# A change to a kernel

A Trainium2 kernel in raw Bass for eight cores. Each change is traced through the code before it is run; then its result is given, and at the end why.

## The inputs

From the reference program:

~~~python
D_MODEL = 1024
BATCH = 16
SEQ = 2048
DEPTH = 2
DEC_BATCH = 128
DEC_SEQ = 8
HEAD_DIM = 64
N_HEADS = D_MODEL // 128
KV_HEADS = N_HEADS // 4
Q_W = N_HEADS * HEAD_DIM
KV_W = KV_HEADS * HEAD_DIM
WINDOW = 128
CHUNK = 128
GM_GROUPS = 4
GM_W = D_MODEL // 2
GM_GW = GM_W // GM_GROUPS
SC_W = D_MODEL // 2
CONV_W = 3
D_FF = 2816
N_BRANCH = 3
IN_COLS = Q_W + 2 * KV_W + 2 * GM_W + 3 * SC_W
ALPHA = (2.0 * DEPTH) ** 0.25
BETA = (8.0 * DEPTH) ** -0.25
LN_EPS = 1e-5
def setup_inputs(seed: int = 0) -> dict:
    key = jax.random.key(seed)
    ks = iter(jax.random.split(key, 32))
    def nrm(shape, scale):
        return jax.random.normal(next(ks), shape, jnp.float32) * scale
    L, D = DEPTH, D_MODEL
    return {
        "x_prompt": nrm((BATCH, SEQ, D), 1.0),
        "x_sample": nrm((DEC_BATCH, DEC_SEQ, D), 1.0),
        "cache_k_win": nrm((L, DEC_BATCH, WINDOW, KV_HEADS, HEAD_DIM), 1.0),
        "cache_v_win": nrm((L, DEC_BATCH, WINDOW, KV_HEADS, HEAD_DIM), 1.0),
        "state_mixconv": nrm((L, DEC_BATCH, CONV_W - 1, SC_W), 1.0),
        "state_ffnconv": nrm((L, DEC_BATCH, CONV_W - 1, 2 * D_FF), 1.0),
        "w_in": nrm((L, D, IN_COLS), D ** -0.5),
        "w_gate": nrm((L, D, N_BRANCH * D), D ** -0.5),
        "b_gate": nrm((L, N_BRANCH * D), 0.1),
        "gmlp_ln_g": 1.0 + nrm((L, GM_W), 0.1),
        "gmlp_ln_b": nrm((L, GM_W), 0.1),
        "gmlp_ws": nrm((L, GM_GROUPS, CHUNK, CHUNK), CHUNK ** -0.5),
        "gmlp_bs": 1.0 + nrm((L, GM_GROUPS, CHUNK), 0.1),
        "mixconv_w": nrm((L, CONV_W, SC_W), CONV_W ** -0.5),
        "attn_sinks": nrm((L, N_HEADS), 0.5),
        "p_attn": nrm((L, Q_W, D), BETA * Q_W ** -0.5),
        "p_gmlp": nrm((L, GM_W, D), BETA * GM_W ** -0.5),
        "p_conv": nrm((L, SC_W, D), BETA * SC_W ** -0.5),
        "w_o": nrm((L, D, D), BETA * D ** -0.5),
        "ln1_g": 1.0 + nrm((L, D), 0.1),
        "ln1_b": nrm((L, D), 0.1),
        "w_up": nrm((L, D, 2 * D_FF), D ** -0.5),
        "ffn_conv_w": nrm((L, CONV_W, 2 * D_FF), CONV_W ** -0.5),
        "ffn_conv_b": nrm((L, 2 * D_FF), 0.02),
        "w_down": nrm((L, D_FF, D), BETA * D_FF ** -0.5),
        "ln2_g": 1.0 + nrm((L, D), 0.1),
        "ln2_b": nrm((L, D), 0.1),
    }
~~~

## The kernel

This version passes the check below. Parts that the changes do not touch are left out, as marked.

~~~python
import numpy as np
from contextlib import ExitStack
import concourse.bass as bass
import concourse.mybir as mybir
from concourse.bass_utils import run_bass_kernel_spmd
F32 = mybir.dt.float32
BF16 = mybir.dt.bfloat16
AF = mybir.ActivationFunctionType
ALU = mybir.AluOpType
D = 1024
DFF = 2816
NUP = 44
L = 2
# ... lines 14 to 18 left out
UP_PIECES = [[(0, 2), (2, 2), (4, 2), (6, 2), (8, 2), (10, 1)],
             [(11, 2), (13, 2), (15, 2), (17, 2), (19, 2), (21, 1)]]
# ... lines 21 to 28 left out
    def inc(self, *event):
        self.n += self.step
        assert not self.final or self.table[event] == self.n, event
        self.table[event] = self.n
        return self.sem, self.step
    def after(self, *event):
        if self.final:
            return self.sem, self.table[event]
        return self.sem, self.step
# ... lines 38 to 45 left out
    def wait_ge(self, sem, value):
        if self.seen.get(sem.name, 0) < value:
            self.e.wait_ge(sem, value)
            self.seen[sem.name] = value
class Group:
    def __init__(self, gi, b, g, ngrp):
        self.gi, self.b, self.g = gi, b, g
        self.fold = gi == 0
        self.nt = 9 if self.fold else 8
        self.halves = [(0, 512), (512, 512)] + ([(1024, 128)] if self.fold else [])
        self.nh = len(self.halves)
        self.first = g == 0
        self.last = g == ngrp - 1
        assert not (self.fold and self.last)
        self.state_tile = 8 if self.fold else 7 if self.last else None
        self.state_out = self.state_tile is not None
    def half_of(self, t):
        return t // 4
def mixer_steps(nt):
# ... lines 65 to 83 left out
    while proj or att:
        two = nt == 9 and proj and proj[0][0] == 'gu'
        if proj:
            out.append(proj.pop(0))
# ... lines 88 to 103 stand in the diff
    hs = range(3 if nt == 9 else 2)
    late = [(j, which, h) for h in hs[1:] for j in range(4) for which in 'ag'] if hf == 0 else []
    out = late + [(j, which, h) for j in range(11 if hf else 4, hf * 11 + 10) for which in 'ag' for h in hs]
# ... lines 107 to 118 stand in the diff
    return [early(i) for i in range(8)] + up_rest(nt, hf)
class Prog:
    def __init__(self, nseq, seqlen, table, final):
        self.nseq, self.seqlen = nseq, seqlen
        self.ngrp = seqlen // 1024
# ... lines 124 to 126 left out
        self.groups = []
# ... lines 128 to 130 left out
    def declare(self):
# ... lines 132 to 162 left out
        self.scr = nc.dram_tensor("wscr", [L, N_PIECE, 128, SLOT_EL], BF16, kind="Internal").ap()
# ... lines 164 to 170 left out
        self.mcp = dout("mcp", [L, ns, 2, 512])
        self.fcp = dout("fcp", [L, ns, 2, 2 * DFF])
        self.kws = dout("kws", [L, 16, 128, 128])
        self.vws = dout("vws", [L, 16, 128, 128])
        self.mcs = dout("mcs", [L, 32, 512])
        self.fcs = dout("fcs", [L, 32, 2 * DFF])
        self.gvs = dout("gvs", [L, 128, 512])
    def alloc(self, es):
# ... lines 179 to 182 left out
        self.xT = sb("xT", [128, 8, 1152], BF16)
# ... lines 184 to 199 left out
        self.identf = sb("identf", [128, 128], F32)
        self.identb = sb("identb", [128, 128], BF16)
# ... lines 202 to 210 left out
        self.stg0 = sb("stg0", [128, 256], F32)
        self.stg1 = sb("stg1", [128, 512], F32)
        self.vaugc = sb("vaugc", [128, 16, 2, 65], BF16)
        self.pb = es.enter_context(nc.psum_tensor("pb", [128, 8, 512], F32))
        low = self.macc[:, 0:2, :].rearrange("p a b -> p (a b)").bitcast(BF16)
        high = self.macc[:, 2:4, :].rearrange("p a b -> p (a b)")
        self.kcT = low.rearrange("p (q s) -> p q s", q=16)
# ... lines 218 to 223 stand in the diff
        self.pe_done = count("pe_done")
        self.act_done = count("act_done")
        self.dve_done = count("dve_done")
# ... lines 227 to 229 left out
        self.wd_in = count("wd_in", 16)
        self.wd_saved = [count("wd_saved%d" % i, 16) for i in range(2)]
        self.const_in = count("const_in", 16)
# ... lines 233 to 239 stand in the diff
        self.gln_in = count("gln_in", 16)
        self.ln_in = count("ln_in", 16)
        self.k_cache_in = count("k_cache_in", 16)
# ... lines 243 to 249 left out
        self.st_out = [count("st_out%d" % i, 16) for i in range(2)]
    def make_pieces(self):
        self.pieces = []
        for grp in self.groups:
            for l in range(L):
                first = len(self.pieces)
                def add(parts, pe_event):
                    nel = max(off + k * n for (off, (k, n), _) in parts)
                    self.pieces.append(dict(parts=parts, l=l, pidx=len(self.pieces) - first, nel=nel,
                                            fresh=grp.gi == 0, pe_event=pe_event))
# ... lines 260 to 262 left out
                add(win(C_Q, 512), ('q', gi, l, 3, grp.nh - 1))
                add(win(C_K, 256), ('v', gi, l, grp.nt - 1))
# ... lines 265 to 271 stand in the diff
                    for i in range(3):
                        c0 = i * 1024 + dp * 256
# ... lines 274 to 276 left out
                for ch in range(2):
                    add([(0, (8, 512), self.w_o[l, :, ch * 512:(ch + 1) * 512].rearrange("(k p) c -> p k c", p=128))],
                        ('wo', gi, l, grp.nt - 1))
# ... lines 280 to 286 stand in the diff
                assert len(self.pieces) - first == N_PIECE
# ... lines 288 to 299 left out
    def x_bf16(self, n, t):
        i = (t % (4 if n else 5)) * 2
        return self.tb[:, i:i + 2, :].rearrange("p a b -> p (a b)")
    def sc_tile(self, c, h):
        return self.ffs[:, 4 + c % 2, :] if h == 2 else self.tf[:, 2 + (c % 2) * 2 + h, :]
# ... lines 305 to 311 stand in the diff
        return self.act_done.after(what, *ev)
# ... lines 313 to 317 left out
    def tensor(self, e):
        w = Waits(e)
        pe, act, dve, pool = self.pe_done, self.act_done, self.dve_done, self.pool_done
        xT, ar, pb = self.xT, self.ar, self.pb
        freed = [None] * 8
        used = [0]
        def take(reader, *tile, banks=1):
            used[0] += used[0] % banks
            b = used[0] % 8
            used[0] += banks
            for i in range(b, b + banks):
                if freed[i] is not None:
                    w.wait_ge(*freed[i])
                freed[i] = reader
            self.bank_of[tile] = b
            return pb[:, b, :] if banks == 1 else pb[:, b:b + 2, :].rearrange("p a b -> p (a b)")
        w.wait_ge(*pool.after('identf'))
        def params():
            for l in range(L):
# ... lines 337 to 341 left out
                e.transpose(p[:, 208:212], st[0:4, 256:384], self.identf[0:4, 0:4]).then_inc(*pe.inc('prm', l))
        def gmlp_prep(grp, l):
# ... lines 344 to 349 left out
            if grp.fold:
                w.wait_ge(*dve.after('gws_wide', gi, l))
                p = take(dve.after('wst_s', gi, l), 'wst_s', gi, l)
                for g in range(4):
# ... lines 354 to 360 stand in the diff
            for kc in range(8):
                r = e.matmul(p[:, 0:cols], lhsT=wv[:, kc, c0:c0 + 128], rhs=xT[:, kc, h0:h0 + cols],
# ... lines 363 to 380 left out
        def gmlp_block(grp, l, t):
# ... lines 382 to 385 left out
            u, c0 = 12 + t // 2, (t % 2) * 512
# ... lines 387 to 391 left out
        def cache_prep(grp, l):
            gi = grp.gi
            for q8 in range(2):
# ... lines 395 to 398 left out
                r.then_inc(*pe.inc('kcT', gi, l, q8))
# ... lines 400 to 404 left out
        def mixer(grp, l):
# ... lines 406 to 415 stand in the diff
                elif what == 'k':
# ... lines 417 to 430 left out
            for what, i in mixer_steps(nt):
# ... lines 432 to 447 left out
                elif what == 'sc':
                    w.wait_ge(*self.w_in_slot[n_sc % NSLOT].after(n_sc))
                    feature_major(grp, n_sc, self.wview(n_sc, 0, 8, 512), i * 128, 8, from_x, ('sc', gi, l, i),
                                  [act.after('sc', gi, l, i, h) for h in range(nh)])
                elif what == 'sh':
# ... lines 453 to 459 stand in the diff
                    token_major(ph, 512, grp.state_tile, self.wview(n_sh, 0, 8, 512)).then_inc(*pe.inc('mc', gi, l))
# ... lines 461 to 519 left out
        def sample_cached(grp, l):
# ... lines 521 to 524 left out
            for q in range(16):
                for gI in range(2):
                    col = ((q % 8) * 2 + gI) * 32
# ... lines 528 to 543 left out
        def sample_up(grp, l, j, which, k, wv):
            gi = grp.gi
            j0, nj = (UP_PIECES[0] + UP_PIECES[1])[k]
# ... lines 547 to 557 left out
        def merge(grp, l):
            gi, nt, nh = grp.gi, grp.nt, grp.nh
# ... lines 560 to 577 left out
        def wo(grp, l):
            gi, nt = grp.gi, grp.nt
            n = self.piece(gi, l, 19)
            w.wait_ge(*dve.after('merged', gi, l, 6, grp.nh - 1))
# ... lines 582 to 584 left out
            for t in range(nt):
                p = take(dve.after('x1', gi, l, t), 'wo', gi, l, t, banks=2)
                order = [(ch, kc) for ch in range(2) for kc in range(8)]
# ... lines 588 to 612 stand in the diff
                        token_major(p, nj * 128, grp.state_tile, wv).then_inc(*pe.inc('us', gi, l, j0, part))
            def down(p, hf, t, js):
                for ch in range(2):
                    for jl in js:
                        r = e.matmul(p[:, ch * 512:(ch + 1) * 512], lhsT=ar[:, 11 + jl, t * 128:(t + 1) * 128],
                                     rhs=ar[:, jl, ch * 512:(ch + 1) * 512], start=(jl == 0), stop=(jl == 10))
# ... lines 619 to 626 stand in the diff
                for t in range(nt):
                    p = take(dve.after('x2', gi, l, hf, t), 'dn', gi, l, hf, t, banks=2)
                    if t == 0:
                        w.wait_ge(*pool.after('h', gi, l, hf * 11 + 8, 0))
                        down(p, hf, t, range(9))
# ... lines 632 to 637 stand in the diff
                merge(grp, l)
                wo(grp, l)
                nxt = self.after_layer(grp, l)
# ... lines 641 to 649 left out
    def scalar(self, e):
# ... lines 651 to 653 left out
        def ps(*tile):
            return self.pb[:, self.bank_of.get(tile, 0), :]
# ... lines 656 to 664 left out
        def scale_x(grp, n, t):
            gi = grp.gi
            w.wait_ge(*dve.after('ln', gi, n, t, 'rstd'))
            if self.cast_on_vector(grp, n, t):
                w.wait_ge(*dve.after('xb', gi, n, t))
            e.activation(self.x_tok[:, t, :], self.x_tok[:, t, :], AF.Identity, bias=0.0, scale=self.lnst[:, t % 4, 15:16]).then_inc(
                *act.inc('ln', gi, n, t, 'scaled'))
        def cast_x(grp, n, t):
# ... lines 673 to 680 stand in the diff
            elif what == 's':
# ... lines 682 to 687 stand in the diff
                e.copy(ar[:, unit, h0:h0 + cols], ps(*ev, h)[:, 0:cols]).then_inc(*act.inc(*ev, h))
# ... lines 689 to 692 left out
        def mixer(grp, l):
            gi, nt = grp.gi, grp.nt
# ... lines 695 to 701 stand in the diff
                    w.wait_ge(*pe.after('q', gi, l, c, h))
                    e.copy(ar[:, c, h0:h0 + cols], ps('q', gi, l, c, h)[:, 0:cols]).then_inc(*act.inc('q', gi, l, c, h))
                elif what == 'k':
# ... lines 705 to 710 left out
                    e.copy(self.kT[:, 128 + h0:128 + h0 + cols], ps('k', gi, l, i)[:, 0:cols]).then_inc(*act.inc('k', gi, l, i))
# ... lines 712 to 721 left out
            for what, i in mixer_steps(nt):
                if what == 'gu':
                    evict(grp, 4 + i, 'gu', gi, l, i)
                elif what == 'gv':
                    root('gv', gi, l, i)
                    if i == 8:
                        w.wait_ge(*dve.after('gvn', gi, l, i))
                        e.copy(ar[:, 16, 0:512], self.ffs[:, 0:4, :].rearrange("p a b -> p (a b)")).then_inc(*act.inc('gvn', gi, l, i))
                elif what == 'sb':
                    evict(grp, 8 + i, 'sb', gi, l, i)
                elif what == 'sc':
                    w.wait_ge(*pe.after('sc', gi, l, i))
                    for h, (h0, cols) in enumerate(grp.halves):
# ... lines 735 to 741 stand in the diff
                elif what == 'score':
# ... lines 743 to 761 left out
                elif what == 's1':
                    w.wait_ge(*pe.after('pv0', gi, l))
                    for hq in range(2):
                        for gI in range(2):
                            src = ps('pv0', gi, l, hq)[0:65, 0:512].rearrange("p (q g h t) -> p q g h t", q=8, g=2, h=4)
# ... lines 767 to 797 left out
        def ffn(grp, l):
            gi, nt, nh = grp.gi, grp.nt, grp.nh
# ... lines 800 to 811 left out
            nxt = self.after_layer(grp, l)
            n_up = [0]
            def up(j, which, h):
                n_up[0] += 1
                h0, cols = grp.halves[h]
                col = j if which == 'a' else 22 + j
                w0, w1, w2 = (self.p_fcw(l, k, col) for k in range(3))
                w.wait_ge(*pe.after('up', gi, l, j, which, h))
                p = ps('up', gi, l, j, which, h)
                if j >= 3:
                    w.wait_ge(*pool.after('h', gi, l, j - 3, h))
                elif j == 2 and nxt:
                    w.wait_ge(*pe.after('wst_s' if nxt[0].fold else 'wst', nxt[0].gi, nxt[1]))
                e.activation(self.ff_slot(j, which, h)[:, 0:cols], p[:, 0:cols], AF.Identity,
                             bias=self.p_fcb(l, col), scale=w2).then_inc(*act.inc('tap2', gi, l, j, which, h))
                if h < 2 and not (grp.last and h == 1):
                    if h == 1 and not grp.first:
                        w.wait_ge(*pool.after('edge1', gi, l, j, which, 0))
                    elif h == 0 and not grp.first:
                        w.wait_ge(*pool.after('edge1', gi - 1, l, j, which, 1))
                    edge = self.upc[:, l, col, (grp.g * 2 + h) % 2, :]
# ... lines 833 to 844 stand in the diff
                        w.wait_ge(*self.stage_before['us' + part, gi, l, j0])
                        e.copy(stg[:, 0:nj * 128], ps('us', gi, l, j0, part)[:, 0:nj * 128]).then_inc(
                            *act.inc('us', gi, l, j0, part))
            for hf in range(2):
                if hf == 0:
                    for what, i in steps(UP_ACT9 if grp.fold else UP_ACT):
                        if what == 'i':
                            up(*early(i))
                        else:
                            norm_step(grp, 2 * l + 1, what, i)
                for item in up_rest(nt, hf):
# ... lines 856 to 867 stand in the diff
                merge(grp, l)
                for what, i in steps(WO_ACT9 if grp.fold else WO_ACT):
                    norm_step(grp, 2 * l + 1, what, i)
                ffn(grp, l)
    def vector(self, e):
# ... lines 873 to 875 left out
        def ps(*tile):
            return self.pb[:, self.bank_of.get(tile, 0), :]
# ... lines 878 to 881 left out
        e.tensor_copy(self.identb[:], self.identf[:]).then_inc(*dve.inc('identb'))
# ... lines 883 to 918 left out
        def ln_rows(grp, n, t):
# ... lines 920 to 926 left out
            e.scalar_tensor_tensor(x, x, st[:, 12:13], self.lnbc[:, 0, :], ALU.subtract, ALU.mult).then_inc(*dve.inc('ln', gi, n, t, 'g'))
            inverse('ln', gi, n, t)
# ... lines 929 to 935 stand in the diff
            gi = grp.gi
# ... lines 937 to 974 left out
        def mixer(grp, l):
            gi, nt, nh = grp.gi, grp.nt, grp.nh
# ... lines 977 to 989 left out
            for what, i in mixer_steps(nt):
# ... lines 991 to 1015 left out
                elif what == 'sh':
                    w.wait_ge(*pe.after('sh', gi, l, i))
                    for h, (h0, cols) in enumerate(grp.halves):
                        src = ps('sh', gi, l, i, h)[:, 0:cols]
                        scv = self.sc_tile(i, h)[:, 0:cols]
                        if h < 2:
                            dst = uT[:, i, 2 + h0:2 + h0 + cols]
                        else:
                            dst = self.uTs[:, i, :].rearrange("p (s j) -> p s j", j=10)[:, :, 2:10]
# ... lines 1025 to 1037 stand in the diff
                            w.wait_ge(*self.stage_before['stage1', gi, l])
                        e.tensor_tensor(self.stg1[:, :], ps('mc_h', gi, l)[:, 0:512], tf[:, 2, :], ALU.mult).then_inc(*dve.inc('mc', gi, l))
# ... lines 1040 to 1115 left out
        def wo(grp, l, nxt):
            gi, nt = grp.gi, grp.nt
            w.wait_ge(*dve.so_far())
            for t in range(nt):
# ... lines 1120 to 1125 left out
                e.scalar_tensor_tensor(x, x, ALPHA, ps2('wo', gi, l, t), ALU.mult, ALU.add).then_inc(*dve.inc('x1', gi, l, t))
# ... lines 1127 to 1130 left out
        def taps(grp, l, j, which, h):
            gi = grp.gi
            cols = grp.halves[h][1]
            col = j if which == 'a' else 22 + j
            w0, w1 = self.p_fcw(l, 0, col), self.p_fcw(l, 1, col)
            w.wait_ge(*pe.after('up', gi, l, j, which, h))
            ev = (gi, l, j, which, h)
            p = ps('up', *ev)[:, 0:cols]
# ... lines 1139 to 1146 stand in the diff
            else:
                c0 = c0.rearrange("p (s j) -> p s j", j=8)
                p = p.rearrange("p (s j) -> p s j", j=8)
                cy = ps('up', *ev)[:, 128:160].rearrange("p (s r) -> p s r", r=2)
                e.scalar_tensor_tensor(c0[:, :, 1:8], p[:, :, 0:7], w1, c0[:, :, 1:8], ALU.mult, ALU.add).then_inc(*dve.inc('tap1', *ev))
                w.wait_ge(*dve.after('tap1', *ev))
                e.scalar_tensor_tensor(c0[:, :, 2:8], p[:, :, 0:6], w0, c0[:, :, 2:8], ALU.mult, ALU.add).then_inc(*dve.inc('tap0', *ev))
                w.wait_ge(*dve.after('tap0', *ev))
                e.scalar_tensor_tensor(c0[:, :, 0:1], cy[:, :, 1:2], w1, c0[:, :, 0:1], ALU.mult, ALU.add).then_inc(*dve.inc('past1', *ev))
                w.wait_ge(*dve.after('past1', *ev))
                e.scalar_tensor_tensor(c0[:, :, 0:2], cy[:, :, 0:2], w0, c0[:, :, 0:2], ALU.mult, ALU.add).then_inc(*dve.inc('past0', *ev))
# ... lines 1158 to 1174 left out
        for grp in self.groups:
            for l in range(L):
                mixer(grp, l)
                merge(grp, l)
                nxt = self.after_layer(grp, l)
# ... lines 1180 to 1183 left out
    def pool(self, e):
# ... lines 1185 to 1191 left out
        def load(n):
# ... lines 1193 to 1206 left out
            else:
                src = self.scr[pc['l'], pc['pidx'], :, 0:pc['nel']]
# ... lines 1209 to 1228 left out
        def load_xb(gi, t):
            if gi >= len(self.groups) or t >= self.groups[gi].nt:
# ... lines 1231 to 1240 stand in the diff
        def ln_out(grp, n, t):
# ... lines 1242 to 1270 left out
        for grp in self.groups:
            gi, nh = grp.gi, grp.nh
            for l in range(L):
# ... lines 1274 to 1297 left out
                def product(j, which, h):
# ... lines 1299 to 1301 left out
                    col = j if which == 'a' else 22 + j
                    ev = (gi, l, j, which, h)
                    if h < 2 and not (grp.first and h == 0):
                        c0 = self.ff_slot(j, which, h)
                        edge = self.upc[:, l, col, 1 - (grp.g * 2 + h) % 2, :]
# ... lines 1307 to 1333 left out
    def sync(self, e):
# ... lines 1335 to 1358 left out
        def save_wd(grp, l, hf):
            if grp.gi:
                return
            w.wait_ge(*self.wd_in.after(0, l, hf))
# ... lines 1363 to 1378 stand in the diff
                pg, pl = (gi, l - 1) if l else (gi - 1, L - 1)
                w.wait_ge(*dve.after('merged', pg, pl, 7, self.groups[pg].nh - 1))
# ... lines 1381 to 1396 left out
        def mixer(grp, l):
# ... lines 1398 to 1404 left out
            if grp.state_out:
                w.wait_ge(*act.after('kv_stage', gi, l))
                if not grp.fold:
                    e.dma_start(out=self.kwp[l, grp.b], in_=self.stg0[:, 0:128]).then_inc(*self.kv_out.inc(gi, l, 0))
                    e.dma_start(out=self.vwp[l, grp.b], in_=self.stg0[:, 128:256]).then_inc(*self.kv_out.inc(gi, l, 1))
                else:
                    e.dma_start(out=self.kws[l][:, 120:128, :], in_=self.stg0[:, 0:128]).then_inc(*self.kv_out.inc(gi, l, 0))
                    e.dma_start(out=self.vws[l][:, 120:128, :], in_=self.stg0[:, 128:256]).then_inc(*self.kv_out.inc(gi, l, 1))
# ... lines 1413 to 1416 left out
            if grp.fold:
                w.wait_ge(*dve.after('gvn', gi, l, 8))
# ... lines 1419 to 1432 stand in the diff
            if k >= 12:
                return
            j0, nj = (UP_PIECES[0] + UP_PIECES[1])[k]
            b = k % 3
            if k >= 3:
                j1, nj1 = (UP_PIECES[0] + UP_PIECES[1])[k - 3]
                w.wait_ge(*pe.after('up', 0, l, j1 + nj1 - 1, 'g', 2))
            else:
                w.wait_ge(*dve.after('merged', 0, l, 7, 2))
            for i, which in enumerate('ag'):
                c0 = self.us_column(l, which, j0)
                e.dma_start(out=self.sfst[b * 32:b * 32 + 32, i * nj * 128:(i + 1) * nj * 128],
                            in_=self.sffn[l][:, c0:c0 + nj * 128]).then_inc(*self.sffn_in[b].inc(0, l, k, which))
        def ffn(grp, l):
            gi, nt = grp.gi, grp.nt
# ... lines 1448 to 1479 stand in the diff
                        dst = self.y_p[grp.b, r0:r0 + 128, :] if t < 8 else self.y_s
                        e.dma_start(out=dst, in_=self.x_tok[:, t, :]).then_inc(*self.y_out[t].inc(gi))
                        if nxt and t < 8:
                            w.wait_ge(*self.y_out[t].after(gi))
# ... lines 1484 to 1499 stand in the diff
            gi = grp.gi
            for l in range(L):
                mixer(grp, l)
                if l == 0 and gi == 0:
                    for t in range(9):
                        src = self.xp[0, t * 128:(t + 1) * 128, :] if t < 8 else self.xs
                        e.dma_start(out=self.x_tok[:, t, :], in_=src).then_inc(*self.x_in[t].inc('x', 0))
# ... lines 1507 to 1509 left out
                    save(n + i + NSLOT)
# ... lines 1511 to 1518 stand in the diff
                if grp.fold:
# ... lines 1520 to 1525 left out
    def stage_order(self):
        self.stage_before = {}
        last0 = last1 = None
        for grp in self.groups:
# ... lines 1530 to 1549 stand in the diff
        with ExitStack() as es:
# ... lines 1551 to 1648 left out
~~~

## The check

Each version is built for the chip and then run in the instruction-level simulator with its race detector on. The run must end, and the outputs must be finite and agree with the reference within bounds. A version can fail by a data race, a semaphore race, a deadlock, NaN or inf, wrong values, a read of memory that it has not written, or a refusal by the build. The simulator fills memory that was never written with NaN and refuses most reads of bytes that still belong to an earlier tile. The race detector takes semaphore waits and drains, with what follows from them, as order. Queue order serves between TensorE's matmuls and transposes, except in the row-tile case below; on another engine it does not order a compute instruction's write after an earlier compute instruction's read, whatever the distance. It also counts as data races, when nothing orders them, two engines on one PSUM bank and 32-partition quadrant, reads included; two matmuls from different row tiles of one tiling mode into one bank and quadrant; and two Pool instructions in which different Q7 cores both read or both write the same 16 partitions, the cores being counted from each operand's start partition. A wait on an engine's compute instruction covers its earlier compute instructions. Most reads of SBUF or PSUM bytes last written under another tensor's name are refused, padding included.

## Change 1, to the kernel above

~~~diff
--- before.py
+++ after.py
@@ -88,16 +88,21 @@
         for _ in range(min(len(att), 2 if two else 1)):
             out.append(att.pop(0))
     return out
-WO_ACT = 'r0 s0 r1 s1 c0 r2 s2 c1 r3 s3 c2 r4 c3 s4 r5 s5 c4 r6 s6'
-UP_ACT = 'i0 r7 c5 i1 c6 i2 s7 i3 i4 i5 i6 i7'
-DN_ACT = 'r0 s0 r1 s1 c0 r2 s2 c1 r3 s3 c2 r4 c3 s4 r5 s5 c4 r6 s6'
-QKV_PE = 'q0 q1 q2 q3 k0 v0 v1 v2 v3'
-QKV_ACT = 'q0 c5 r7 q1 c6 q2 s7 q3 k0'
-END_ACT = 'r0 s0 r1 s1 r2 s2 r3 s3 r4 s4 r5 s5 r6 s6 r7 s7'
-WO_ACT9 = WO_ACT + ' c5 r7 s7 c6 r8'
-UP_ACT9 = 'i0 c7 i1 s8 i2 i3 i4 i5 i6 i7'
-DN_ACT9 = DN_ACT + ' c5 r7 s7 c6 r8'
-QKV_ACT9 = 'q0 q1 c7 q2 s8 q3 k0'
+WO_ACT = 'r0 s0 r1 s1 c0 r2 s2 c1 e0 r3 s3 c2 e1 r4 c3 s4 e2 r5 e3 s5'
+UP_PE = 'i0 i1 T4 i2 T5 i3 i4 T6 i5 T7 i6 i7'
+UP_ACT = 'i0 c4 r6 e4 s6 r7 c5 i1 e5 i2 c6 e6 s7 i3 e7 i4 i5 i6 i7'
+DN_ACT = 'r0 s0 r1 s1 c0 r2 s2 e0 c1 r3 s3 e1 c2 r4 s4 e2 c3 r5 s5 e3 c4 r6 s6'
+QKV_PE = 'q0 q1 T5 q2 q3 T6 k0 T7 v0 v1 v2 v3'
+QKV_ACT = 'e4 q0 c5 r7 q1 e5 q2 c6 s7 q3 e6 k0 e7'
+END_ACT = 'r0 s0 e0 r1 s1 e1 r2 s2 e2 r3 s3 e3 r4 s4 e4 r5 s5 e5 r6 s6 e6 e7 r7 s7'
+WO_ACT9 = WO_ACT + ' c4 r6 s6 e4'
+UP_PE9 = 'i0 i1 T5 i2 T6 i3 i4 T7 i5 T8 i6 i7'
+UP_ACT9 = 'i0 c5 r7 e5 s7 r8 c6 i1 e6 i2 c7 e7 s8 i3 e8 i4 i5 i6 i7'
+DN_ACT9 = DN_ACT + ' e4 c5 r7 s7'
+QKV_PE9 = 'q0 q1 T6 q2 q3 T7 k0 T8 v0 v1 v2 v3'
+QKV_ACT9 = 'e5 q0 c6 r8 q1 e6 q2 c7 s8 q3 e7 k0 e8'
+END_ACT9 = END_ACT + ' r8 s8'
+FIRST = 'T0 T1 T2 T3 q0 q1 q2 q3 k0 v0 v1 v2 v3 T4 T5 T6 T7 q4 q5 q6 q7 k1 v4 v5 v6 v7 T8 q8 q9 q10 q11 k2 v8'
 def steps(text):
     return [(x[0], int(x[1:])) for x in text.split()]
 def up_rest(nt, hf):
@@ -107,12 +112,14 @@
     return out + [(hf * 11 + 10, which, h) for h in hs for which in 'ag']
 def early(i):
     return i // 2, 'ag'[i % 2], 0
-def qkv_order(nt, act, fresh):
-    first = QKV_PE
-    if act and not fresh:
-        first = QKV_ACT9 if nt == 9 else QKV_ACT
+def qkv_order(grp, l, act):
+    if grp.gi == 0 and l == 0:
+        return steps(FIRST.replace('T', 'e') if act else FIRST)
+    first = (QKV_ACT9 if act else QKV_PE9) if grp.nt == 9 else QKV_ACT if act else QKV_PE
+    if l == 0:
+        first = 'q0 q1 q2 q3 k0 v0 v1 v2 v3'
     out = steps(first) + steps('q4 q5 q6 q7 k1 v4 v5 v6 v7')
-    return out + (steps('q8 q9 q10 q11 k2 v8') if nt == 9 else [])
+    return out + (steps('q8 q9 q10 q11 k2 v8') if grp.nt == 9 else [])
 def up_order(nt, hf):
     if hf:
         return up_rest(nt, hf)
@@ -218,6 +225,7 @@
         self.ckst = high.bitcast(BF16).rearrange("p (q c) -> p q c", q=16)
         self.o0T = high[0:65, :]
         self.o0w = self.o0T.rearrange("p (g h q t) -> p g h q t", g=2, h=4, q=16)
+        self.stc = self.stg1[:, 0:96]
         self.sfst = self.tb[:, 8:10, :].rearrange("p a b -> p (a b)").bitcast(F32)
         def count(name, step=1):
             return Count(nc, es, name, self.table, self.final, step)
@@ -233,7 +241,6 @@
         self.prm_in = [count("prm_in%d" % i, 16) for i in range(L)]
         self.x_in = [count("x_in%d" % t, 16) for t in range(9)]
         self.xb_in = [count("xb_in%d" % i, 16) for i in range(5)]
-        self.xT_in = [count("xT_in%d" % t, 16) for t in range(9)]
         self.y_out = [count("y_out%d" % t, 16) for t in range(9)]
         self.gws_in = count("gws_in", 16)
         self.gbs_in = count("gbs_in", 16)
@@ -265,7 +272,7 @@
                 add(win(C_GU, 512), ('gu', gi, l, 3))
                 add(win(C_GV, 512), ('gv', gi, l, grp.nt - 1))
                 add(win(C_SB, 512), ('sb', gi, l, 3))
-                end = ('mc', gi, l) if grp.state_out else ('sh', gi, l, 3)
+                end = ('mc', gi, l) if grp.fold else ('sh', gi, l, 3)
                 add(win(C_SC, 512), end)
                 add(win(C_SH, 512), end)
                 for dp in range(4):
@@ -280,7 +287,7 @@
                 for hf in range(2):
                     for (j0, nj) in UP_PIECES[hf]:
                         n = nj * 128
-                        end = ('us', gi, l, j0, 'g') if grp.state_out else ('up', gi, l, j0 + nj - 1, 'g', grp.nh - 1)
+                        end = ('us', gi, l, j0, 'g') if grp.fold else ('up', gi, l, j0 + nj - 1, 'g', grp.nh - 1)
                         add([(0, (8, n), self.w_up[l, :, j0 * 128:j0 * 128 + n].rearrange("(k p) c -> p k c", p=128)),
                              (8 * n, (8, n), self.w_up[l, :, DFF + j0 * 128:DFF + j0 * 128 + n].rearrange("(k p) c -> p k c", p=128))],
                             end)
@@ -305,7 +312,7 @@
     def us_column(self, l, which, j0):
         return (j0 if which == 'a' else 22 + j0) * 128
     def cast_on_vector(self, grp, n, t):
-        return t == grp.nt - 1 and n < 2 * L
+        return t == grp.nt - 1 and 0 < n < 2 * L
     def end_of_use(self, what, *ev):
         if what == 'up':
             return self.dve_done.after('past0' if ev[-1] == 2 else 'tap0', *ev)
@@ -354,7 +361,19 @@
                     r = e.transpose(p[:, g * 128:(g + 1) * 128], self.macc[:, 2, g * 128:(g + 1) * 128], self.identf[:])
                 r.then_inc(*pe.inc('wst_s', gi, l))
         def build_xT(grp, n, t):
-            w.wait_ge(*self.xT_in[t].after(grp.gi, n))
+            gi = grp.gi
+            if self.cast_on_vector(grp, n, t):
+                w.wait_ge(*dve.after('xb', gi, n, t))
+            elif n:
+                w.wait_ge(*act.after('xb', gi, n, t))
+            else:
+                w.wait_ge(*dve.after('identb'))
+                w.wait_ge(*self.xb_in[t % 5].after(gi, t))
+            p = take(act.after('xT', gi, n, t), 'xT', gi, n, t)[:].bitcast(BF16)
+            xb = self.x_bf16(n, t)
+            for kc in range(8):
+                r = e.transpose(p[:, kc * 128:(kc + 1) * 128], xb[:, kc * 128:(kc + 1) * 128], self.identb[:])
+            r.then_inc(*pe.inc('xT', gi, n, t))
         def half_major(grp, h, wv, c0, *ev):
             h0, cols = grp.halves[h]
             p = take(self.end_of_use(*ev, h), *ev, h)
@@ -406,10 +425,12 @@
             gi, nt, nh = grp.gi, grp.nt, grp.nh
             n = self.piece(gi, l, 0)
             wq, wkv = self.wview(n, 0, 8, 512), self.wview(n + 1, 0, 8, 256)
-            for what, i in qkv_order(nt, False, l == 0):
+            for what, i in qkv_order(grp, l, False):
+                if what == 'T':
+                    build_xT(grp, 2 * l, i)
+                    continue
                 half = i if what == 'k' else i // 4
-                for t in range(4 * half, min(4 * half + 4, nt)):
-                    build_xT(grp, 2 * l, t)
+                w.wait_ge(*act.after('xT', gi, 2 * l, min(4 * half + 3, nt - 1)))
                 if what == 'q':
                     w.wait_ge(*self.w_in_slot[n % NSLOT].after(n))
                     half_major(grp, half, wq, (i % 4) * 128, 'q', gi, l, i % 4)
@@ -453,7 +474,7 @@
                     w.wait_ge(*self.w_in_slot[n_sh % NSLOT].after(n_sh))
                     feature_major(grp, n_sh, self.wview(n_sh, 0, 8, 512), i * 128, 8, from_x, ('sh', gi, l, i),
                                   [dve.after('u', gi, l, i, h) for h in range(nh)])
-                elif what == 'mc' and grp.state_out:
+                elif what == 'mc' and grp.fold:
                     pc = take(act.after('mc_c', gi, l), 'mc_c', gi, l)
                     ph = take(dve.after('mc', gi, l), 'mc_h', gi, l)
                     token_major(pc, 512, grp.state_tile, self.wview(n_sc, 0, 8, 512))
@@ -588,25 +609,28 @@
                 if t == 0:
                     order = [(ch, kc) for ch in range(2) for kc in range(7)] + [(0, 7), (1, 7)]
                 for ch, kc in order:
+                    if t == nt - 1 and (ch, kc) == (1, 0):
+                        build_xT(grp, 2 * l + 1, nt - 5)
                     if kc == 7:
                         w.wait_ge(*dve.after('merged', gi, l, 7, grp.nh - 1))
                     r = e.matmul(p[:, ch * 512:(ch + 1) * 512], lhsT=ar[:, 16 + kc, t * 128:(t + 1) * 128],
                                  rhs=wv[ch][:, kc, 0:512], start=(kc == 0), stop=(kc == 7))
                 r.then_inc(*pe.inc('wo', gi, l, t))
+                if 4 <= t < nt - 1:
+                    build_xT(grp, 2 * l + 1, t - 4)
         def ffn(grp, l):
             gi, nt, nh = grp.gi, grp.nt, grp.nh
             n = self.piece(gi, l, 21)
             def up(j, which, h):
                 k, (j0, nj) = next((k, pc) for k, pc in enumerate(UP_PIECES[0] + UP_PIECES[1]) if pc[0] <= j < pc[0] + pc[1])
                 w.wait_ge(*self.w_in_slot[(n + k) % NSLOT].after(n + k))
-                for t in range(4 * h, min(4 * h + 4, nt)):
-                    build_xT(grp, 2 * l + 1, t)
+                w.wait_ge(*act.after('xT', gi, 2 * l + 1, min(4 * h + 3, nt - 1)))
                 wv = self.wview(n + k, 0 if which == 'a' else 8 * nj * 128, 8, nj * 128)
                 if h == 2:
                     sample_up(grp, l, j, which, k, wv)
                 else:
                     half_major(grp, h, wv, (j - j0) * 128, 'up', gi, l, j, which)
-                if grp.state_out and (j, which, h) == (j0 + nj - 1, 'g', nh - 1):
+                if grp.fold and (j, which, h) == (j0 + nj - 1, 'g', nh - 1):
                     for part in 'ag':
                         p = take(act.after('us', gi, l, j0, part), 'us', gi, l, j0, part)
                         wv = self.wview(n + k, 0 if part == 'a' else 8 * nj * 128, 8, nj * 128)
@@ -619,8 +643,11 @@
                 return r
             for hf in range(2):
                 if hf == 0:
-                    for i in range(8):
-                        up(*early(i))
+                    for what, i in steps(UP_PE9 if grp.fold else UP_PE):
+                        if what == 'T':
+                            build_xT(grp, 2 * l + 1, i)
+                        else:
+                            up(*early(i))
                 for item in up_rest(nt, hf):
                     up(*item)
                 w.wait_ge(*self.wd_in.after(gi, l, hf))
@@ -632,6 +659,14 @@
                     w.wait_ge(*pool.after('h', gi, l, hf * 11 + 10, min(t // 4, nh - 1)))
                     r = down(p, hf, t, range(9, 11) if t == 0 else range(11))
                     r.then_inc(*pe.inc('dn', gi, l, hf, t))
+                    if hf == 1 and l < L - 1 and t >= 3:
+                        build_xT(grp, 2 * l + 2, t - 3)
+                    if hf == 1 and l == L - 1 and t < 8 and gi + 1 < len(self.groups):
+                        build_xT(self.groups[gi + 1], 0, t)
+                    if grp.last and (hf, t) == (1, 0):
+                        w.wait_ge(*act.after('state', gi, l, 21, 'g', 1))
+                        p = take(act.after('states', gi, l), 'states', gi, l)
+                        e.transpose(p[0:96, 0:128], self.stc[:], self.identf[:]).then_inc(*pe.inc('states', gi, l))
         for grp in self.groups:
             for l in range(L):
                 mixer(grp, l)
@@ -673,8 +708,13 @@
             gi = grp.gi
             w.wait_ge(*pool.after('ln', gi, n, t, 'out'))
             if t >= 4:
-                w.wait_ge(*self.xT_in[t - 4].after(gi, n))
+                w.wait_ge(*pe.after('xT', gi, n, t - 4))
             e.copy(self.x_bf16(n, t), self.x_tok[:, t, :]).then_inc(*act.inc('xb', gi, n, t))
+        def take_xT(grp, n, t):
+            gi = grp.gi
+            w.wait_ge(*pe.after('xT', gi, n, t))
+            e.copy(self.xT[:, :, t * 128:(t + 1) * 128],
+                   ps('xT', gi, n, t)[:].bitcast(BF16).rearrange("p (k t) -> p k t", k=8)).then_inc(*act.inc('xT', gi, n, t))
         def norm_step(grp, n, what, t):
             if what == 'r':
                 root('ln', grp.gi, n, t)
@@ -682,6 +722,8 @@
                 scale_x(grp, n, t)
             elif what == 'c':
                 cast_x(grp, n, t)
+            else:
+                take_xT(grp, n, t)
         def evict(grp, unit, *ev):
             w.wait_ge(*pe.after(*ev))
             for h, (h0, cols) in enumerate(grp.halves):
@@ -695,7 +737,7 @@
             if gi == 0 and l > 0:
                 for i in range(2):
                     w.wait_ge(*self.wd_saved[i].after(l - 1, 1))
-            for what, i in qkv_order(nt, True, l == 0):
+            for what, i in qkv_order(grp, l, True):
                 if what == 'q':
                     c, h = i % 4, i // 4
                     h0, cols = grp.halves[h]
@@ -735,7 +777,7 @@
                         if i >= 2:
                             w.wait_ge(*dve.after('u', gi, l, i - 2, h))
                         e.copy(self.sc_tile(i, h), ps('sc', gi, l, i, h)[:, 0:cols]).then_inc(*act.inc('sc', gi, l, i, h))
-                elif what == 'mc' and grp.state_out:
+                elif what == 'mc' and grp.fold:
                     w.wait_ge(*pe.after('mc', gi, l))
                     w.wait_ge(*dve.after('u', gi, l, 2, 0))
                     e.copy(tf[:, 2, :], ps('mc_c', gi, l)[:, 0:512]).then_inc(*act.inc('mc_c', gi, l))
@@ -833,12 +875,19 @@
                     e.activation(edge[:, 0:2], p[:, cols - 2:cols], AF.Identity, bias=0.0, scale=w0)
                     e.activation(edge[:, 2:3], p[:, cols - 1:cols], AF.Identity, bias=0.0, scale=w1).then_inc(
                         *act.inc('edge', gi, l, j, which, h))
+                elif h == 1:
+                    if l > 0:
+                        w.wait_ge(*pe.after('states', gi, l - 1))
+                    elif gi > 1:
+                        w.wait_ge(*pe.after('states', gi - self.ngrp, L - 1))
+                    e.copy(self.stc[:, 0:88].rearrange("p (r c) -> p r c", r=2)[:, :, col], p[:, cols - 2:cols]).then_inc(
+                        *act.inc('state', gi, l, j, which, h))
                 if which == 'g':
                     pend.append((j, h, n_up[0]))
                 while pend and pend[0][2] <= n_up[0] - 2:
                     finish()
                 j0, nj = next(pc for pc in UP_PIECES[0] + UP_PIECES[1] if pc[0] <= j < pc[0] + pc[1])
-                if grp.state_out and (j, which, h) == (j0 + nj - 1, 'g', grp.nh - 1):
+                if grp.fold and (j, which, h) == (j0 + nj - 1, 'g', grp.nh - 1):
                     for part in 'ag':
                         stg = self.stg0 if part == 'a' else self.stg1
                         w.wait_ge(*pe.after('us', gi, l, j0, part))
@@ -856,12 +905,19 @@
                     up(*item)
                 while pend:
                     finish()
+                if hf == 1 and grp.last:
+                    w.wait_ge(*pe.after('states', gi, l))
+                    w.wait_ge(*self.stage_before['states', gi, l])
+                    e.copy(self.stg0[0:96, 0:128], ps('states', gi, l)[0:96, 0:128]).then_inc(*act.inc('states', gi, l))
                 if hf == 1 and l < L - 1:
                     for what, i in steps(DN_ACT9 if grp.fold else DN_ACT):
                         norm_step(grp, 2 * l + 2, what, i)
                 elif hf == 1:
-                    for what, i in steps(END_ACT + (' r8 s8' if grp.fold else '')):
-                        norm_step(grp, 2 * L, what, i)
+                    for what, i in steps(END_ACT9 if grp.fold else END_ACT):
+                        if what != 'e':
+                            norm_step(grp, 2 * L, what, i)
+                        elif gi + 1 < len(self.groups):
+                            take_xT(self.groups[gi + 1], 0, i)
         for grp in self.groups:
             for l in range(L):
                 mixer(grp, l)
@@ -929,7 +985,7 @@
             if self.cast_on_vector(grp, n, t):
                 w.wait_ge(*dve.after('ln', gi, n, t, 'rstd'))
                 if t >= 4:
-                    w.wait_ge(*self.xT_in[t - 4].after(gi, n))
+                    w.wait_ge(*pe.after('xT', gi, n, t - 4))
                 e.scalar_tensor_tensor(self.x_bf16(n, t), x, st[:, 15:16], self.lnbc[:, 1, :], ALU.mult, ALU.add).then_inc(
                     *dve.inc('xb', gi, n, t))
         def gmlp_block(grp, l, t):
@@ -1025,13 +1081,20 @@
                             src = src.rearrange("p (s j) -> p s j", j=8)
                             scv = scv.rearrange("p (s j) -> p s j", j=8)
                         w.wait_ge(*act.after('sc', gi, l, i, h))
+                        if grp.last and h == 1:
+                            if l > 0:
+                                w.wait_ge(*pe.after('states', gi, l - 1))
+                            elif gi > 1:
+                                w.wait_ge(*pe.after('states', gi - self.ngrp, L - 1))
+                            e.tensor_tensor(self.stc[:, 88:96].rearrange("p (r c) -> p r c", r=2)[:, :, i], src[:, cols - 2:cols],
+                                            scv[:, cols - 2:cols], ALU.mult).then_inc(*dve.inc('mc_col', gi, l, i))
                         e.tensor_tensor(dst, src, scv, ALU.mult).then_inc(*dve.inc('u', gi, l, i, h))
                     conv_chunk(grp, l, i)
                 elif what == 'mc':
                     if not grp.last:
                         w.wait_ge(*dve.after('u', gi, l, 3, 1))
                         e.tensor_copy(self.ucar[:, l, :, :], uT[:, :, 1024:1026]).then_inc(*dve.inc('u_carry_out', gi, l))
-                    if grp.state_out:
+                    if grp.fold:
                         w.wait_ge(*act.after('mc_c', gi, l))
                         w.wait_ge(*pe.after('mc', gi, l))
                         if ('stage1', gi, l) in self.stage_before:
@@ -1139,8 +1202,7 @@
             c0 = self.ff_slot(j, which, h)[:, 0:cols]
             w.wait_ge(*act.after('tap2', *ev))
             if h < 2:
-                if not (grp.last and h == 1):
-                    w.wait_ge(*act.after('edge', *ev))
+                w.wait_ge(*act.after('state' if grp.last and h == 1 else 'edge', *ev))
                 e.scalar_tensor_tensor(c0[:, 1:cols], p[:, 0:cols - 1], w1, c0[:, 1:cols], ALU.mult, ALU.add).then_inc(*dve.inc('tap1', *ev))
                 w.wait_ge(*dve.after('tap1', *ev))
                 e.scalar_tensor_tensor(c0[:, 2:cols], p[:, 0:cols - 2], w0, c0[:, 2:cols], ALU.mult, ALU.add).then_inc(*dve.inc('tap0', *ev))
@@ -1231,10 +1293,9 @@
                 return
             grp = self.groups[gi]
             if t >= 5:
-                w.wait_ge(*self.xT_in[t - 5].after(gi, 0))
+                w.wait_ge(*pe.after('xT', gi, 0, t - 5))
             elif gi > 0:
-                for t2 in range(self.groups[gi - 1].nt):
-                    w.wait_ge(*self.xT_in[t2].after(gi - 1, 2 * L - 1))
+                w.wait_ge(*pe.after('xT', gi - 1, 2 * L - 1, self.groups[gi - 1].nt - 1))
             r0 = grp.g * 1024 + t * 128
             src = self.xp[grp.b, r0:r0 + 128, :] if t < 8 else self.xs
             e.dma_start(out=self.x_bf16(0, t), in_=src).then_inc(*self.xb_in[t % 5].inc(gi, t))
@@ -1363,16 +1424,6 @@
             for i, (u0, u1) in enumerate(((0, 6), (6, 11))):
                 e.dma_start(out=self.scr_wd[l, hf, :, u0 * 1024:u1 * 1024].rearrange("p (u c) -> p u c", c=1024),
                             in_=self.ar[:, u0:u1, 0:1024]).then_inc(*self.wd_saved[i].inc(l, hf))
-        def transpose_x(grp, n, t):
-            gi = grp.gi
-            if self.cast_on_vector(grp, n, t) and n:
-                w.wait_ge(*dve.after('xb', gi, n, t))
-            elif n:
-                w.wait_ge(*act.after('xb', gi, n, t))
-            else:
-                w.wait_ge(*self.xb_in[t % 5].after(gi, t))
-            e.dma_start_transpose(out=self.xT[:, :, t * 128:(t + 1) * 128], in_=self.x_bf16(n, t)).then_inc(
-                *self.xT_in[t].inc(gi, n))
         def gmlp_prep(grp, l):
             gi = grp.gi
             if gi or l:
@@ -1419,14 +1470,11 @@
                 e.dma_start(out=self.gvs[l], in_=self.ffs[:, 0:4, :].rearrange("p a b -> p (a b)")).then_inc(*self.gvs_out.inc(l))
             save(n + 3 + NSLOT)
             save(n + 4 + NSLOT)
-            if grp.state_out:
+            if grp.fold:
                 w.wait_ge(*dve.after('mc', gi, l))
-                if not grp.fold:
-                    e.dma_start(out=self.mcp[l, grp.b], in_=self.stg1[126:128, :]).then_inc(*self.st_out[1].inc('mc', gi, l, 0))
-                else:
-                    for r in range(2):
-                        e.dma_start(out=self.mcs[l].rearrange("(s r) c -> s r c", r=2)[:, r, :],
-                                    in_=self.stg1[6 + r:128:8, :]).then_inc(*self.st_out[1].inc('mc', gi, l, r))
+                for r in range(2):
+                    e.dma_start(out=self.mcs[l].rearrange("(s r) c -> s r c", r=2)[:, r, :],
+                                in_=self.stg1[6 + r:128:8, :]).then_inc(*self.st_out[1].inc('mc', gi, l, r))
             save(n + 5 + NSLOT)
             save(n + 6 + NSLOT)
         def load_past(l, k):
@@ -1448,32 +1496,27 @@
             n = self.piece(gi, l, 21)
             for hf in range(2):
                 for (j0, nj) in UP_PIECES[hf]:
-                    if grp.state_out:
+                    if grp.fold:
                         for i, which in enumerate('ag'):
                             stg = self.stg0 if which == 'a' else self.stg1
                             cc = self.us_column(l, which, j0)
                             cols = nj * 128
                             w.wait_ge(*act.after('us', gi, l, j0, which))
-                            if not grp.fold:
-                                e.dma_start(out=self.fcp[l, grp.b][:, cc:cc + cols], in_=stg[126:128, 0:cols]).then_inc(
-                                    *self.st_out[i].inc('us', gi, l, j0, 0))
-                            else:
-                                for r in range(2):
-                                    e.dma_start(out=self.fcs[l].rearrange("(s r) c -> s r c", r=2)[:, r, cc:cc + cols],
-                                                in_=stg[6 + r:128:8, 0:cols]).then_inc(*self.st_out[i].inc('us', gi, l, j0, r))
+                            for r in range(2):
+                                e.dma_start(out=self.fcs[l].rearrange("(s r) c -> s r c", r=2)[:, r, cc:cc + cols],
+                                            in_=stg[6 + r:128:8, 0:cols]).then_inc(*self.st_out[i].inc('us', gi, l, j0, r))
                     save(n + NSLOT)
                     n += 1
                     if grp.fold:
                         load_past(l, n - self.piece(gi, l, 21) + 2)
-                if hf == 1 and l < L - 1:
-                    for t in range(nt):
-                        transpose_x(grp, 2 * l + 2, t)
+                if hf == 1 and grp.last:
+                    w.wait_ge(*act.after('states', gi, l))
+                    e.dma_start(out=self.fcp[l, grp.b].rearrange("r (c p) -> (r c) p", p=128), in_=self.stg0[0:88, 0:128]).then_inc(
+                        *self.st_out[0].inc('states', gi, l, 0))
+                    e.dma_start(out=self.mcp[l, grp.b].rearrange("r (c p) -> (r c) p", p=128), in_=self.stg0[88:96, 0:128]).then_inc(
+                        *self.st_out[0].inc('states', gi, l, 1))
                 if hf == 1 and l == L - 1:
                     nxt = self.groups[gi + 1] if gi + 1 < len(self.groups) else None
-                    if nxt:
-                        w.wait_ge(*pe.after('up', gi, l, 21, 'g', grp.nh - 1))
-                        for t in range(min(nxt.nt, 5)):
-                            transpose_x(nxt, 0, t)
                     for t in range(nt):
                         w.wait_ge(*pool.after('ln', gi, 4, t, 'out'))
                         r0 = grp.g * 1024 + t * 128
@@ -1484,16 +1527,12 @@
                             r0 = nxt.g * 1024 + t * 128
                             e.dma_start(out=self.x_tok[:, t, :], in_=self.xp[nxt.b, r0:r0 + 128, :]).then_inc(
                                 *self.x_in[t].inc('x', nxt.gi))
-                        if nxt and t + 5 < nxt.nt:
-                            transpose_x(nxt, 0, t + 5)
                 if hf == 0:
                     save_wd(grp, l, 1)
-        for t in range(4):
-            transpose_x(self.groups[0], 0, t)
+        for i in range(2):
+            w.wait_ge(*self.xb_in[2 + i].after(0, 2 + i))
         constants()
         gmlp_prep(self.groups[0], 0)
-        for t in range(4, 9):
-            transpose_x(self.groups[0], 0, t)
         for n in range(NSLOT):
             save(n)
         for grp in self.groups:
@@ -1511,8 +1550,6 @@
                 nxt = self.after_layer(grp, l)
                 if nxt:
                     gmlp_prep(*nxt)
-                for t in range(grp.nt):
-                    transpose_x(grp, 2 * l + 1, t)
                 save_wd(grp, l, 0)
                 for i in range(12, 14):
                     save(n + i + NSLOT)
@@ -1530,20 +1567,22 @@
             if not grp.state_out:
                 continue
             gi = grp.gi
-            nr = 2 if grp.fold else 1
             for l in range(L):
                 if last0:
                     self.stage_before['stage0', gi, l] = last0
                 last0 = self.kv_out.after(gi, l, 1)
-                if last1:
-                    self.stage_before['stage1', gi, l] = last1
-                last1 = self.st_out[1].after('mc', gi, l, nr - 1)
-                for hf in range(2):
-                    for (j0, nj) in UP_PIECES[hf]:
+                if grp.fold:
+                    if last1:
+                        self.stage_before['stage1', gi, l] = last1
+                    last1 = self.st_out[1].after('mc', gi, l, 1)
+                    for (j0, nj) in UP_PIECES[0] + UP_PIECES[1]:
                         self.stage_before['usa', gi, l, j0] = last0
                         self.stage_before['usg', gi, l, j0] = last1
-                        last0 = self.st_out[0].after('us', gi, l, j0, nr - 1)
-                        last1 = self.st_out[1].after('us', gi, l, j0, nr - 1)
+                        last0 = self.st_out[0].after('us', gi, l, j0, 1)
+                        last1 = self.st_out[1].after('us', gi, l, j0, 1)
+                else:
+                    self.stage_before['states', gi, l] = last0
+                    last0 = self.st_out[0].after('states', gi, l, 1)
     def build(self):
         nc = self.nc
         self.declare()
~~~

### Trace

1. The hunks, in order.
   - Step strings gain `T`/`e` items (`UP_PE`, `FIRST`). `qkv_order` takes `grp, l`.
   - `stc = self.stg1[:, 0:96]` is added and `xT_in` is dropped.
   - Piece ends use `mc`/`us` for fold only.
   - `cast_on_vector` gets `0 < n`.
   - PE: `build_xT` becomes eight transposes into one PSUM bank, called from qkv, `wo`, `up` and `down`. A `states` transpose is added.
   - ACT: `take_xT`, `state` columns into `stc`, and a `states` copy into `stg0`.
   - DVE: `mc_col` into `stc[:, 88:96]`; the taps wait on `state`.
   - Pool: `load_xb` waits on PE's `xT`.
   - Sync: DMA transposes are removed, mc/us outputs become fold-only, and `states` outputs go to `fcp`/`mcp`.
   - `stage_order` chains stage1 for fold only.

2. Item counts. `WO_ACT` takes e0 to e3. With nt=8, `wo` builds T0, T1, T2 after t=4, 5, 6 and T3 inside t=7. `UP_PE` has T4 to T7 and `UP_ACT` e4 to e7. With nt=9, T0 to T3 follow t=4..7, T4 falls in t=8, and T5 to T8 come in `UP_PE9`. ACT takes e4 at the end of `WO_ACT9`, then e5 to e8. Down with nt=8 builds T0 to T4, then `QKV_PE` T5 to T7. With nt=9 it builds T0 to T5, then T6 to T8. ACT's lists hold the same indices in the same order.

3. Can the bank rotation deadlock? Take bank 0 for wo4, where a next layer follows: wo4 0-1, T0 2, wo5 4-5, T1 6, wo6 0-1, T2 2 (needs e0), wo7 4-5, T3 6 (needs e1), `wst` 7, i0 0, i1 1, T4 2 (e2), i2 3, T5 4, i3 5, i4 6 (e3), T6 7 (DVE's `wst`), i5 0 (tap0 of i0), T7 1 (tap0 of i1), i6 2 (e4). ACT runs i0, c4, r6, e4, s6, r7, c5, i1, e5, i2, c6, e6, s7, i3, e7. e6 needs T6, which PE issues after i4, and i4 needs only bank 6, freed by e3. e7 needs T7, hence i1's taps, whose `tap2` is already done. DVE's `wst` and taps need r7, which is earlier still. The DVE loop's lag lies in left-out lines. The printed lines show no cycle.

4. Is `xT` overwritten while matmuls read it? `take_xT` waits `pe.after('xT', ...)`. PE issues that transpose after the old `xT`'s last matmul: `wo` follows the mixer and merge, and down follows every up. The wait therefore covers those reads. Matmuls then wait `act.after('xT', ..., min(4*half+3, nt-1))`, and ACT evicts in ascending order, so the half is complete.

5. Are the transposes legal? Eight 128-column bf16 outputs make 1024 × 2 = 2048 bytes, one bank, in even unit-step runs. The Trainium skill's PSUM page says such a transpose lands each element at its own address. ACT may read bf16 from PSUM. `identb` is covered by `dve.after('identb')` for n=0.

6. The bf16 slots. For n>0, `cast_x` at t>=4 waits for PE's T(t-4), four slots apart. For n=0, `load_xb` at t>=5 waits T(t-5), five slots apart. For a later group it waits the previous group's last `xT` of n=3, which PE issues after the earlier ones. These close.

7. Contents of `stc`. ACT writes `(r c)` with 44 columns: col and 44+col, for both halves and j=0..21, at h=1. DVE writes 88 + 4r + i for i=0..3. All 96 columns over 128 partitions are filled before the transpose. PE waits `state` of (21, 'g', 1), the last ACT write. `mc_col` precedes DVE's `merged`, on which PE has waited. The output `p[0:96,0:128]` has rows r*44+c, and `"r (c p) -> (r c) p"` is the same order. The values line up.

8. `stg0`. ACT's `states` copy waits `stage_before['states']`, which is `kv_out(gi,l,1)`. The next `stage0` entry is `st_out[0]` of `states` 1, after both DMAs. No gap appears here.

9. `stg1` over time. Its earlier user is fold, gi=0. ACT copies the `g` part and sync issues `in_=stg[6 + r:128:8, 0:cols]` on `st_out[1]`. At l=1, j0=21, nj=1, these DMAs read columns 0:128. Each earlier one is waited on through `usg`. What waits for this last pair?

10. With `seqlen` 2048, `ngrp` is 2, so gi=1 is a last group. Its first `stc` writers are DVE's `mc_col` at l=0, i=0, h=1, then ACT's `state`. Both guards read `if l > 0: ... elif gi > 1: ...`. For gi=1, l=0 neither arm runs. The preceding printed waits are `pe.after('sh')` and `act.after('sc')` for DVE, and `pe.after('up')` for ACT. None names `st_out[1]`.

11. Does the chain cover it indirectly? The old code had `stage_before['stage1', 1, 0] = last1`, and DVE's `mc` waited on it. The new `stage_order` sets `stage1` only under `if grp.fold`. After gi=0, l=1, `last1` equals `st_out[1].after('us',0,1,21,1)` and no later entry uses it. gi=1's `stage0` gets `last0`, that is `st_out[0]` for the `a` part, whose DMAs are issued before the `g` ones. A full count there says nothing about the later `g` reads. PE, Pool and ACT waits cover their own instructions and what those engines had waited for, which in the table never includes this last count, and ACT's `us` copy precedes the DMA.

12. Could queue order close it? Sync later waits `y_out[t]`, a different semaphore. The Trainium skill's DMA page says DMA completion is not FIFO per issuing engine, and that the completion semaphore is the ordering available to a kernel. The waits printed before DVE's first `mc_col` name no later DMA's count, so on the printed lines queue order does not cover these two reads there. A wait hidden in left-out sync lines cannot be excluded, but the printed order table, where the wait was kept, no longer carries it.

13. The access is a real overlap: partitions 6, 14, ... and 7, 15, ..., columns 88:96 for DVE and 0:88 for ACT, all inside the DMA's 0:128. The old data would normally have left long before, so values would likely be right. The missing order remains on every schedule.

14. The added sync wait on `xb_in[2]` for 16 is met only by the first load, since the slot's second load follows PE's T2, which waited on that load. It closes.

15. Weighing: transposes, banks and layouts hold on the printed lines. The fault met is the unordered overwrite of `stg1` at gi=1, l=0 against fold's last `fcs` output DMAs. The forecast is a data race report.

Verdict before the run: it fails with a data race (chance of passing: 17 in 100).

### Result

The version failed with a data race.

~~~text
RaceCondition: Single-core race (core 0)
WRITE(stg1) without proper synchronization with prior op READ(stg1) that updates st_out1 to 816, but this WRITE only waited on st_out1 >= 800. The prior op is SDMA packets on HWDGE queue of SP (qSPDynamicHW) engines 0,1,2,3,4,5,6,7,8,9,10,11,12,13,14,15 (#308 on engine 0).
Prior Instruction I-49594 :  SP DMACopy out=[dt.float32@fcs_set+185728:[[11264, 16], [1, 128]]] in=[dt.float32@stg1_set+3072:[[4096, 16], [1, 128]]] queue=qSPDynamicHW mode=Copy oob_is_err=True cce_op=AluOpType.bypass single_packet=False ant_dge_precooked=False  update:S[st_out1]+=16
Current Instruction I-37656 : DVE TensorTensor out=[dt.float32@stg1_set+88:[[512, 128], [4, 2]]] in=[dt.float32@pb_set+2046:[[4096, 128], [1, 2]], dt.float32@tf_set+2046:[[4096, 128], [1, 2]]] op=AluOpType.mult  update:S[dve_done]++1
~~~

## Trying a fix

Steps 9 to 11 found it: DVE's `mc_col` write to `stg1` has `st_out1 >= 800`, while the last `fcs` read brings 816. For gi=1, l=0, `stage_order` must keep `last1` and DVE wait on it; `merged` and PE carry that order to ACT's first `state`.

~~~diff
--- before.py
+++ after.py
@@ -1083,4 +1083,6 @@
                         w.wait_ge(*act.after('sc', gi, l, i, h))
                         if grp.last and h == 1:
+                            if ('stage1', gi, l) in self.stage_before:
+                                w.wait_ge(*self.stage_before['stage1', gi, l])
                             if l > 0:
                                 w.wait_ge(*pe.after('states', gi, l - 1))
@@ -1582,4 +1584,7 @@
                         last1 = self.st_out[1].after('us', gi, l, j0, 1)
                 else:
+                    if last1:
+                        self.stage_before['stage1', gi, l] = last1
+                        last1 = None
                     self.stage_before['states', gi, l] = last0
                     last0 = self.st_out[0].after('states', gi, l, 1)
~~~

DVE now waits for 816 before the first column enters `stc`, and ACT's columns follow through `merged`, PE and `up`. Sync issues those reads in the fold's ffn without needing gi=1, so no cycle appears. No later increment of `st_out1` exists. Later `stc` writers keep their `states` waits. The remaining risk is a second fault hidden by this one, in the new transposes or in `load_xb`, whose calls are left out. Chance of passing: 80 in 100.

The patched version passed the check.

The run confirms that the new order suffices for the race detector and closes no cycle; the patched version was not run on a chip. It cures the fault and gives up only the unordered reuse of `stg1`. "the last `fcs` read brings 816" and "DVE now waits for 816" are false: 816 is the r=0 DMA, and the stored `last1` is the r=1 count, 832. No other printed place needs mending.

## Why change 1 failed

The deciding rule is in the Trainium skill's DMA page: a wait for a DMA's full completion count orders it against later work, and here nothing that the write had waited for implied that count. Before the change, `stage_before['stage1', gi, l] = last1` also served the last group, and DVE's `mc` write of `stg1` waited on it. A chip has the same hazard: `fcs` could receive new `stc` values; not run.

The trace in hindsight. The forecast of a data race was right. Steps 9 to 11 decided it and hold. The message confirms step 10's DVE write; it does not show the ACT write, which the patched version orders through DVE's `merged` and PE. Step 12's doubt about a hidden wait is settled: the message finds the write ordered after no more than 800. Step 3 rested on left-out DVE lines; since the patch only adds order and the patched version passes, the simulator found no deadlock in those lists.

To carry over. When a change gives a staging buffer a new writer and narrows the table that ordered its reuse, follow the last outgoing DMA of the old use to the first new write on each engine, including the first group and layer, where guards on earlier iterations do not apply.
